# A change to a kernel

A Trainium2 kernel in Tile. Each change is traced through the code before it is run; then its result is given, and at the end why.

## The inputs

From the reference program:

~~~python
D_MODEL = 1024
BATCH = 1
SEQ = 256
DEPTH = 2
RET_HEADS = 4
RET_QK_DIM = D_MODEL // RET_HEADS
RET_V_DIM = 2 * RET_QK_DIM
RET_QK_TOTAL = RET_HEADS * RET_QK_DIM
RET_V_TOTAL = RET_HEADS * RET_V_DIM
RET_IN_COLS = 2 * RET_QK_TOTAL + 2 * RET_V_TOTAL
RET_CHUNK = 128
ROPE_BASE = 10000.0
CONV_WIDTH = 3
D_FF = 7 * D_MODEL // 2
N_EXPERTS = 8
TOP_K = 2
NORM_EPS = 1e-6
kernel_name = "hybrid_retention_shortconv_moe"
_drawn_inputs = setup_inputs
def setup_inputs(seed: int = 0) -> dict:
    key = jax.random.key(seed)
    ks = jax.random.split(key, 24)
    def w(k, shape, fan_in):
        return jax.random.normal(k, shape, jnp.float32) * (fan_in ** -0.5)
    def gain(k):
        return 1.0 + 0.02 * jax.random.normal(k, (D_MODEL,), jnp.float32)
    return {
        "x": jax.random.normal(ks[0], (BATCH, SEQ, D_MODEL), jnp.float32),
        "norm_mix0": gain(ks[1]),
        "ret_w_in": w(ks[2], (D_MODEL, RET_IN_COLS), D_MODEL),
        "ret_w_out": w(ks[3], (RET_V_TOTAL, D_MODEL), RET_V_TOTAL),
        "norm_ffn0": gain(ks[4]),
        "ffn_w_gate": w(ks[5], (D_MODEL, D_FF), D_MODEL),
        "ffn_w_up": w(ks[6], (D_MODEL, D_FF), D_MODEL),
        "ffn_w_down": w(ks[7], (D_FF, D_MODEL), D_FF),
        "norm_mix1": gain(ks[8]),
        "conv_w_in": w(ks[9], (D_MODEL, 3 * D_MODEL), D_MODEL),
        "conv_w": w(ks[10], (CONV_WIDTH, D_MODEL), CONV_WIDTH),
        "conv_w_out": w(ks[11], (D_MODEL, D_MODEL), D_MODEL),
        "norm_ffn1": gain(ks[12]),
        "moe_router": w(ks[13], (D_MODEL, N_EXPERTS), D_MODEL),
        "moe_w_gate": w(ks[14], (N_EXPERTS, D_MODEL, D_FF), D_MODEL),
        "moe_w_up": w(ks[15], (N_EXPERTS, D_MODEL, D_FF), D_MODEL),
        "moe_w_down": w(ks[16], (N_EXPERTS, D_FF, D_MODEL), D_FF),
        "norm_final": gain(ks[17]),
    }
def setup_inputs(seed=0):
    import zlib
    import numpy as np
    out = dict(_drawn_inputs(seed))
    spreads = {}
    factors = {}
    for name, (base, spread) in spreads.items():
        noise = np.random.default_rng([zlib.crc32(name.encode()), seed]).standard_normal(out[name].shape)
        drawn = base * np.exp(spread * noise) if base else spread * noise
        out[name] = __import__('jax').numpy.asarray(drawn.astype(out[name].dtype))
    for name, factor in factors.items():
        out[name] = (out[name] * factor).astype(out[name].dtype)
    return out
~~~

## The kernel

This version passes the check below. Parts that the changes do not touch are left out, as marked.

~~~python
from contextlib import ExitStack
import numpy as np
import concourse.bass as bass
import concourse.tile as tile
from concourse import mybir
F32 = mybir.dt.float32
F32R = mybir.dt.float32r
I32 = mybir.dt.int32
BF16 = mybir.dt.bfloat16
AF = mybir.ActivationFunctionType
OP = mybir.AluOpType
AX = mybir.AxisListType
P = 128
S = 256
D = 1024
NE = 8
NU = 14
EPS = 1e-6
N_DENSE = 90
N_MOE = 3 * NU * NE
NPC = N_DENSE + N_MOE
C_ID, C_COS, C_SIN, C_MASK = 0, 128, 384, 640
C_IOTA, C_LT, C_ONES, C_TRI, C_E = 2176, 2304, 2432, 2560, 2624
C_ALL = 2640
R_BUFS = 14
H_BUFS = 4
L_BUFS = 4
LA = 2
WARM = 6
WARM0 = 8
WARM2 = 3
COUNT_AT = 10
MU = 7
CAP = 96
NG = CAP // 32
def consumption_order():
    order = list(range(N_DENSE))
    for s in range(MU * NE):
        order += [N_DENSE + 6 * s + i for i in range(4)]
        if s:
            order += [N_DENSE + 6 * s - 2, N_DENSE + 6 * s - 1]
    return order + [NPC - 2, NPC - 1]
class Trunk:
    def __init__(self, ctx, tc, w, x, gT, gfin, convw, router, cst, eoh, out):
        self.ctx, self.tc, self.nc = ctx, tc, tc.nc
        self.w, self.x, self.convw, self.gfin = w, x, convw, gfin
        self.router, self.cst, self.eoh, self.out, self.gT_dram = router, cst, eoh, out, gT
        self.order = consumption_order()
        pool = lambda name, bufs, **k: ctx.enter_context(tc.tile_pool(name=name, bufs=bufs, **k))
        self.rawp = pool("raw", R_BUFS)
# ... lines 51 to 53 left out
        pool = lambda name, bufs, **k: self.dense.enter_context(tc.tile_pool(name=name, bufs=bufs, **k))
        self.hp = pool("wh", H_BUFS, side="right")
        self.lp = pool("wl", L_BUFS, side="right")
        self.accp = pool("acc", 4, space=bass.MemoryType.PSUM)
        self.psp = pool("ps", 4, space=bass.MemoryType.PSUM)
        self.raw, self.W = {}, {}
        self.extra = set()
        self.n_dma = self.n_split = 0
        self.la, self.limit = LA, 2 * N_DENSE - 1
    def moe_pools(self):
        self.dense.close()
        pool = lambda name, **k: self.ctx.enter_context(self.tc.tile_pool(name=name, reuse_waits="tile", **k))
        self.xp = pool("x", bufs=1, side="right")
        self.gup = pool("gu", bufs=4, space=bass.MemoryType.PSUM)
        self.accp = pool("macc", bufs=2, space=bass.MemoryType.PSUM)
        self.psp = pool("mps", bufs=2, space=bass.MemoryType.PSUM)
    def ps(self):
        return self.psp.tile([P, 512], F32, name="ps")
    def bank(self):
        return self.accp.tile([P, 512], F32, name="acc")
    def banks(self):
        return [[self.bank(), self.bank()] for _ in range(2)]
    def dma_next(self, t=None):
# ... lines 77 to 79 left out
        if t is None:
            t = self.rawp.tile([P, 2048], F32, name="raw")
        else:
            self.extra.add(j)
        cuts = [slice(0, 2048)]
        if j < 2:
            cuts = [slice(0, 1024), slice(1024, 2048)]
        elif j == NPC - 1:
            cuts = [slice(0, 1024), slice(1024, 2048)]
        for f in cuts:
            self.nc.sync.dma_start(t[:, f], self.w[self.order[j]][:, f])
        self.raw[j] = t
        self.n_dma += 1
    def split_next(self, later=None):
        n = self.n_split
        j, half = divmod(n, 2)
        self.W[n] = h, l = self.hp.tile([P, 1024], F32R, name="wh"), self.lp.tile([P, 1024], F32R, name="wl")
        self.n_split += 1
        r = self.raw[j][:, half * 1024:(half + 1) * 1024]
        self.nc.scalar.activation(h, r, AF.Copy)
        def rest(eng):
            eng.tensor_tensor(l, r, h.bitcast(F32), op=OP.subtract)
            if half:
                self.dma_next()
        if later is None:
            rest(self.nc.vector)
        else:
            later.append(rest)
    def ahead(self, n):
        while self.n_split <= min(n, self.limit):
            self.split_next()
    def get(self, piece, half, nk):
        n = 2 * piece + half
        self.ahead(n + self.la)
        return [t.rearrange("p (k c) -> p k c", k=nk) for t in self.W[n]]
    def mm(self, out, lhsT, rhs, start, stop):
        self.nc.tensor.matmul(out, lhsT, rhs, start=start, stop=stop)
    def split(self, h, l, src, scale=None):
        nc = self.nc
        if scale is None:
            nc.scalar.activation(h, src, AF.Copy)
            nc.vector.tensor_tensor(l, src, h.bitcast(F32), op=OP.subtract)
        else:
            nc.scalar.activation(h, src, AF.Copy, scale=scale)
            nc.vector.scalar_tensor_tensor(l, src, scale, h.bitcast(F32), op0=OP.mult, op1=OP.subtract)
    def splits(self, parts):
        nc = self.nc
        for h, l, src, scale in parts:
            nc.scalar.activation(h, src, AF.Copy, scale=scale)
        for h, l, src, scale in parts:
            nc.vector.scalar_tensor_tensor(l, src, scale, h.bitcast(F32), op0=OP.mult, op1=OP.subtract)
    def setup(self):
        nc = self.nc
        self.h = self.com.tile([P, 2, D], F32, name="h")
        self.ident = self.com.tile([P, 128], F32, name="ident")
        self.gT = self.com.tile([P, 4, 8], F32, name="gT")
        self.mhalf = self.com.tile([P, 1], F32, name="mhalf")
        nc.vector.memset(self.mhalf, -0.5)
        self.junk = self.com.tile([P, 512], BF16, name="junk")
        self.zero = self.com.tile([P, 512], BF16, name="zero")
        nc.vector.memset(self.zero, 0.0)
        nc.scalar.activation(self.junk[:, 0:1], self.mhalf, AF.Silu)
        nc.scalar.dma_start(self.ident, self.cst[:, C_ID:C_ID + 128])
        nc.scalar.dma_start(self.gT, self.gT_dram)
        for tb in range(2):
            for hf in range(2):
                f = slice(hf * 512, (hf + 1) * 512)
                nc.sync.dma_start(self.h[:, tb, f], self.x[tb * P:(tb + 1) * P, f])
            if tb == 0:
                self.dma_next()
        while self.n_dma < R_BUFS:
            self.dma_next()
        self.warm(WARM0)
    def warm(self, n):
        p = self.ps()
        for _ in range(n):
            self.nc.tensor.matmul(p, self.zero[:, 0:P], self.zero, start=True, stop=True)
    def late_setup(self):
        nc = self.nc
        self.cm = self.com.tile([P, C_ALL - C_IOTA], F32, name="cm")
        self.gR = self.com.tile([P, 8, 8], F32, name="gR")
        nc.scalar.dma_start(self.cm, self.cst[:, C_IOTA:C_ALL])
        nc.scalar.dma_start(self.gR, self.router)
    def new_xT(self):
        return [self.com.tile([P, 8, 256], F32R, name="xT", bufs=3) for _ in range(2)]
    def powr(self, out, src):
        self.nc.gpsimd.tensor_tensor(out, src, self.mhalf, op=OP.pow)
    def stats(self, tb):
        nc = self.nc
        ss = self.sm.tile([P, 4], F32, name="ss")
        for hf in range(2):
            nc.scalar.activation(self.junk, self.h[:, tb, hf * 512:(hf + 1) * 512], AF.Square,
                                 accum_out=ss[:, hf:hf + 1])
        return self.rstd(ss)
    def rstd(self, ss):
        nc = self.nc
        nc.vector.tensor_tensor(ss[:, 2:3], ss[:, 0:1], ss[:, 1:2], op=OP.add)
        nc.vector.tensor_scalar(ss[:, 2:3], ss[:, 2:3], 1.0 / D, EPS, op0=OP.mult, op1=OP.add)
        r = self.sm.tile([P, 1], F32, name="rs")
        self.powr(r, ss[:, 2:3])
        return r
    def to_T(self, n, xT, gi):
        nc = self.nc
        tb, q = divmod(n, 2)
        p = self.ps().rearrange("p (k t) -> p k t", k=4)
        for k in range(4):
            kb = 4 * q + k
            nc.tensor.transpose(p[:, k], self.h[:, tb, kb * P:(kb + 1) * P], self.ident)
        t = slice(tb * P, (tb + 1) * P)
        return lambda: self.splits([(xT[0][:, 4 * q + k, t], xT[1][:, 4 * q + k, t], p[:, k],
                                     self.gT[:, gi, 4 * q + k:4 * q + k + 1]) for k in range(4)])
    def add(self, n, accs):
        tb, hf = divmod(n, 2)
        hs = self.h[:, tb, hf * 512:(hf + 1) * 512]
        self.nc.vector.tensor_tensor(hs, hs, accs[tb][hf], op=OP.add)
    def stationary_w(self, piece, xT, early=False):
        o = self.ps().rearrange("p (j t) -> p j t", j=2)
        for j in range(2):
            W = self.get(piece, j, 8)
            for q in range(2):
                ks = range(4 * q, 4 * q + 4)
                if early:
                    todo = [(a, b, k) for a, b in ((0, 0), (0, 1), (1, 0)) for k in ks]
                else:
                    todo = [(a, 0, k) for k in ks for a in range(2)] + [(0, 1, k) for k in ks]
                for i, (a, b, k) in enumerate(todo):
                    self.mm(o[:, j], W[b][:, k], xT[a][:, k], q == 0 and i == 0, q == 1 and i == 11)
        return o
    def gate_up(self, piece, x, ntb, mid=None, steps=None, first=2):
        o = [self.ps() for _ in range(ntb)]
        def part(half, tb):
            WH, WL = self.get(piece + half // 2, half % 2, 2)
            for k in range(2):
                kb = 2 * half + k
                self.mm(o[tb], x(0, kb, tb), WH[:, k], kb == 0, False)
                self.mm(o[tb], x(1, kb, tb), WH[:, k], False, False)
            for k in range(2):
                kb = 2 * half + k
                self.mm(o[tb], x(0, kb, tb), WL[:, k], False, kb == 7)
        if steps is not None:
            self.la = min(LA, H_BUFS - 2, first)
            for i, (half, tb) in enumerate(((0, 0), (1, 0), (0, 1), (1, 1), (2, 0), (2, 1), (3, 0), (3, 1))):
                part(half, tb)
                if i in steps:
                    steps[i]()
            self.la = LA
            return o
        for half in range(4):
            for tb in range(ntb):
                part(half, tb)
            if mid is not None and half == 1:
                mid()
        return o
    ALL = ((0, 0), (0, 1), (1, 0), (1, 1))
    def rows(self, piece, y, accs, units, first, last, mid=None):
        for k in range(2):
            if k and mid is not None:
                mid()
            WH, WL = self.get(piece, k, 2)
            for tb, hf in units:
                self.mm(accs[tb][hf], y(0, k, tb), WH[:, hf], first and k == 0, False)
                self.mm(accs[tb][hf], y(1, k, tb), WH[:, hf], False, False)
            for tb, hf in units:
                self.mm(accs[tb][hf], y(0, k, tb), WL[:, hf], False, last and k == 1)
    def finish(self, piece, y, accs, trans, order=(0, 2, 1, 3), hold=1):
        self.la = 1
        ev = None
        for i, n in enumerate(order):
            self.rows(piece, y, accs, (self.ALL[n],), False, True)
            if i == 1:
                self.ahead(2 * piece + H_BUFS - 1)
            self.add(n, accs)
            if ev:
                ev()
            ev = trans(order[i - hold]) if i >= hold else None
        self.la = LA
        return ev
    def swiglu(self, pool, o, rs):
        nc = self.nc
        hs = []
        for p, r in zip(o, rs):
            sg = pool.tile([P, 256], F32, name="sg", bufs=len(o))
            nc.scalar.activation(sg, p[:, 0:256], AF.Silu, scale=r)
            h = pool.tile([P, 256], F32, name="hid", bufs=len(o))
            nc.vector.scalar_tensor_tensor(h, p[:, 256:512], r, sg, op0=OP.mult, op1=OP.mult)
            hs.append(h)
        return hs
    def hid_T(self, pool, hs, out=None):
        nc = self.nc
        ntb = len(hs)
        p = self.ps()[:, 0:ntb * 256].rearrange("p (k t) -> p k t", k=2)
        for tb in range(ntb):
            for k in range(2):
                nc.tensor.transpose(p[:, k, tb * P:(tb + 1) * P], hs[tb][:, k * P:(k + 1) * P], self.ident)
        hH, hL = out or [pool.tile([P, 2, ntb * P], F32R, name=n, bufs=ntb) for n in ("hH", "hL")]
        self.split(hH, hL, p)
        return lambda a, k, tb: (hH, hL)[a][:, k, tb * P:(tb + 1) * P]
    def retention(self, base, rp, after):
        nc = self.nc
        xT = self.new_xT()
        cs = rp.tile([P, 2, 256], F32, name="cs")
        ev = [self.to_T(n, xT, 0) for n in range(2)]
        ev[0]()
        accs = self.banks()
        cos = cs[:, 0:1].to_broadcast([P, 2, 256])
        sin = cs[:, 1:2].to_broadcast([P, 2, 256])
        rs, rsq = [], []
        def rotary(o, name):
            a = rp.tile([P, 2, 256], F32, name="tmp", bufs=2)
            b = rp.tile([P, 2, 256], F32, name="tmp", bufs=2)
            nc.vector.tensor_tensor(a, o, cos, op=OP.mult)
            nc.vector.tensor_tensor(b, o, sin, op=OP.mult)
            r = rp.tile([P, 2, 256], F32, name=name)
            nc.vector.tensor_tensor(r[:, 0], a[:, 0], b[:, 1], op=OP.subtract)
            nc.vector.tensor_tensor(r[:, 1], b[:, 0], a[:, 1], op=OP.add)
            return r
        def transpose_o(og):
            oT = self.com.tile([P, 2, 4, 256], F32R, name="xT", bufs=3)
            for tb in range(2):
                p = self.ps().rearrange("p (k t) -> p k t", k=4)
                for k in range(4):
                    nc.tensor.transpose(p[:, k], og[tb][:, k * P:(k + 1) * P], self.ident)
                f = (slice(None), slice(None), slice(tb * P, (tb + 1) * P))
                self.split(oT[:, 0][f], oT[:, 1][f], p)
            return [lambda a, k, tb, q=q: oT[:, a, 2 * q + k, tb * P:(tb + 1) * P] for q in range(2)]
        x = lambda a, kb, tb: xT[a][:, kb, tb * P:(tb + 1) * P]
        at = base
        prev = oT = None
        for hd in range(4):
            mask = rp.tile([P, 384], F32, name="mask")
            nc.scalar.dma_start(mask, self.cst[:, C_MASK + hd * 384:C_MASK + (hd + 1) * 384])
            if hd == 0:
                def step0():
                    self.to_T(2, xT, 0)()
                def step1():
                    ev[1]()
                def step3():
                    self.to_T(3, xT, 0)()
                    nc.scalar.dma_start(cs, self.cst[:, C_COS:C_COS + 512].rearrange("p (a t) -> p a t", a=2))
                vp = self.gate_up(at, x, 2, None, {0: step0, 1: step1, 3: step3}, 1)
                rs.append(self.stats(0))
                rs.append(self.stats(1))
                for r in rs:
                    r2 = self.sm.tile([P, 1], F32, name="r2")
# ... lines 324 to 326 left out
                self.late_setup()
            else:
                vp = self.gate_up(at, x, 2)
            if hd == 2:
                nc.vector.tensor_tensor(self.gR, self.gR, self.gT[:, 3, :, None].to_broadcast([P, 8, 8]),
                                        op=OP.mult)
            at += 2
            vH = rp.tile([P, 2, 512], F32R, name="vH")
            vL = rp.tile([P, 2, 512], F32R, name="vL")
            for tb in range(2):
                self.split(vH[:, tb], vL[:, tb], vp[tb], rs[tb])
            qT = rotary(self.stationary_w(at, xT), "qT")
            kT = rotary(self.stationary_w(at + 1, xT), "kT")
# ... lines 340 to 342 left out
            sH = rp.tile([P, 384], F32R, name="sH")
            sL = rp.tile([P, 384], F32R, name="sL")
            def scores():
                sp = self.ps()
                for d in range(2):
                    self.mm(sp[:, 0:256], kT[:, d, 0:P], qT[:, d], d == 0, d == 1)
                for d in range(2):
                    self.mm(sp[:, 256:384], kT[:, d, P:256], qT[:, d, P:256], d == 0, d == 1)
                sm = rp.tile([P, 384], F32, name="tmp", bufs=2)
                for tb, f in ((0, slice(0, 256)), (1, slice(256, 384))):
                    nc.vector.scalar_tensor_tensor(sm[:, f], sp[:, f], rs[tb], mask[:, f],
                                                   op0=OP.mult, op1=OP.mult)
                self.split(sH, sL, sm)
            gps = self.gate_up(at, x, 2, scores)
            at += 2
            sgs = []
            for tb in range(2):
                sg = rp.tile([P, 512], F32, name="tmp", bufs=2)
                nc.scalar.activation(sg, gps[tb], AF.Silu, scale=rs[tb])
                sgs.append(sg)
            prev = []
            for tb in range(2):
                o = self.ps()
                blocks = [(0, 0)] if tb == 0 else [(0, P), (1, 256)]
                n = len(blocks)
                for i, (jb, c) in enumerate(blocks):
                    self.mm(o, sH[:, c:c + P], vH[:, jb], i == 0, False)
                    self.mm(o, sL[:, c:c + P], vH[:, jb], False, False)
                    self.mm(o, sH[:, c:c + P], vL[:, jb], False, i == n - 1)
                ss = self.sm.tile([P, 4], F32, name="ss")
                nc.scalar.activation(self.junk, o, AF.Square, accum_out=ss[:, 0:1])
                nc.vector.tensor_scalar(ss[:, 1:2], ss[:, 0:1], rsq[tb], EPS, op0=OP.mult, op1=OP.add)
                self.powr(ss[:, 2:3], ss[:, 1:2])
                nc.vector.tensor_tensor(ss[:, 3:4], ss[:, 2:3], rs[tb], op=OP.mult)
                og = rp.tile([P, 512], F32, name="og", bufs=2)
                nc.vector.scalar_tensor_tensor(og, o, ss[:, 3:4], sgs[tb], op0=OP.mult, op1=OP.mult)
                prev.append(og)
            if hd:
                old = oT
                for q in range(2):
                    if hd == 3 and q:
                        oT = transpose_o(prev)
                    self.rows(at + q, old[q], accs, self.ALL, hd == 1 and q == 0, False)
                at += 2
        self.rows(at, oT[0], accs, self.ALL, False, False)
        return self.finish(at + 1, oT[1], accs, after)
    def ffn(self, base, fp, xT, after, ev):
        x = lambda a, kb, tb: xT[a][:, kb, tb * P:(tb + 1) * P]
        ev()
        accs = self.banks()
        at = base
        hs = rs = None
        for u in range(NU):
            box = {}
            def mid():
                if hs is not None:
                    box["T"] = self.hid_T(fp, hs)
            if u == 0:
                rs = []
                def step1():
                    self.to_T(3, xT, 1)()
                    rs.append(self.stats(0))
                o = self.gate_up(at, x, 2, None, {1: step1})
                rs.append(self.stats(1))
            else:
                o = self.gate_up(at, x, 2, mid)
            at += 2
            hs = self.swiglu(fp, o, rs)
            if u:
                def last():
                    box["last"] = self.hid_T(fp, hs)
                self.rows(at, box["T"], accs, self.ALL, u == 1, False, last if u == NU - 1 else None)
                at += 1
        return self.finish(at, box["last"], accs, after, hold=2)
    def conv(self, base, vp, xT, after, ev):
        nc = self.nc
        wc = vp.tile([P, 8, 3], F32, name="wc")
        nc.scalar.dma_start(wc, self.convw)
        late = [self.to_T(n, xT, 2) for n in (1, 3)]
        for f in [ev] + late:
            f()
        accs = self.banks()
        u = vp.tile([P, 2, 258], F32, name="u")
        nc.vector.memset(u[:, :, 0:2], 0.0)
        c = u[:, :, 2:258]
        rows = vp.tile([P, 2, 256], F32, name="rows")
        r1 = rows[:, 0:1].to_broadcast([P, 2, 256])
        r2 = rows[:, 1:2].to_broadcast([P, 2, 256])
        at = base
        y = None
        parts = lambda yT, ys: self.split(yT[0], yT[1], ys)
        of = lambda yT: lambda a, k, tb: yT[a][:, k, tb * P:(tb + 1) * P]
        for cp in range(4):
            pc = self.stationary_w(at, xT, cp == 0)
            if cp:
                parts(y, ys)
            else:
                rs = [self.stats(tb) for tb in range(2)]
                ph = self.stationary_w(at + 1, xT)
                p = self.ps()
                for tb in range(2):
                    nc.tensor.transpose(p[:, tb * P:(tb + 1) * P], rs[tb].to_broadcast([P, P]), self.ident)
                nc.scalar.activation(rows[:, 0], p[:, 0:256], AF.Copy)
                nc.scalar.activation(rows[:, 1], p[:, 0:256], AF.Square)
            nc.vector.tensor_tensor(c, pc, r2, op=OP.mult)
            if cp:
                ph = self.stationary_w(at + 1, xT)
            nc.vector.tensor_tensor(c, c, ph, op=OP.mult)
            self.ahead(2 * (at + 2) + 2)
            ys = vp.tile([P, 2, 256], F32, name="ysb")
            for j in range(2):
                cb = 2 * cp + j
                nc.vector.tensor_scalar(ys[:, j], u[:, j, 0:256], wc[:, cb, 0:1], None, op0=OP.mult)
                for i in (1, 2):
                    nc.vector.scalar_tensor_tensor(ys[:, j], u[:, j, i:i + 256], wc[:, cb, i:i + 1], ys[:, j],
                                                   op0=OP.mult, op1=OP.add)
            nc.vector.tensor_tensor(ys, ys, r1, op=OP.mult)
            pb = self.stationary_w(at + 2, xT)
            at += 3
            nc.vector.tensor_tensor(ys, ys, pb, op=OP.mult)
            if cp == 3:
                last = self.com.tile([P, 2, 2, 256], F32R, name="xT", bufs=3)
                last = [last[:, a] for a in range(2)]
                parts(last, ys)
            if cp:
                self.rows(at, of(y), accs, self.ALL, cp == 1, False)
                at += 1
            y = [vp.tile([P, 2, 256], F32R, name=n) for n in ("yH", "yL")] if cp < 3 else last
        y = of(y)
        return self.finish(at, y, accs, after, (0, 1, 2, 3))
    def plain_T(self, n):
        nc = self.nc
        if n == 0:
            self.tT = self.com.tile([P, 8, 256], F32, name="xT", bufs=3)
        tb, q = divmod(n, 2)
        p = self.ps().rearrange("p (k t) -> p k t", k=4)
        for k in range(4):
            kb = 4 * q + k
            nc.tensor.transpose(p[:, k], self.h[:, tb, kb * P:(kb + 1) * P], self.ident)
        h, tH, tL = (t[:, tb, q * 512:q * 512 + 512] for t in (self.h, self.tH, self.tL))
        def ev():
            nc.scalar.activation(self.tT[:, 4 * q:4 * q + 4, tb * P:(tb + 1) * P], p, AF.Copy)
            nc.scalar.activation(tH, h, AF.Copy)
            nc.gpsimd.tensor_tensor(tL, h, tH.bitcast(F32), op=OP.subtract)
            if n == 1:
                self.rs0 = self.stats(0)
        return ev
    def moe(self, base, ev, mp):
        nc, tc = self.nc, self.tc
        cm, gR, tT = self.cm, self.gR, self.tT
        iota, LT, ones = (cm[:, c - C_IOTA:c - C_IOTA + 128] for c in (C_IOTA, C_LT, C_ONES))
        tri = cm[:, C_TRI - C_IOTA:C_TRI - C_IOTA + 64].rearrange("p (a b) -> p a b", a=8)
        ebase = cm[:, C_E - C_IOTA:C_E - C_IOTA + 16].rearrange("p (a b) -> p a b", a=2)
        tH, tL = self.tH, self.tL
        small = lambda name, shape: mp.tile([P] + shape, F32, name=name)
        lg, sel, off, pos, gts = (small(n, [2, 8]) for n in ("lg", "sel", "off", "pos", "gts"))
        rs = []
        pl = [self.bank() for _ in range(2)]
        def logits(tb, q):
            for kb in range(4 * q, 4 * q + 4):
                self.mm(pl[tb][:, 0:8], tT[:, kb, tb * P:(tb + 1) * P], gR[:, kb], kb == 0, kb == 7)
        def select(tb):
            nc.vector.tensor_copy(lg[:, tb], pl[tb][:, 0:8])
            le = lg[:, tb, :, None].to_broadcast([P, 8, 8])
            lo = lg[:, tb, None, :].to_broadcast([P, 8, 8])
            c1 = mp.tile([P, 8, 8], F32, name="c1")
            c2 = mp.tile([P, 8, 8], F32, name="c2")
            rank = mp.tile([P, 8], F32, name="rank")
            nc.vector.tensor_tensor(c1, lo, le, op=OP.is_gt)
            nc.vector.tensor_tensor(c2, lo, le, op=OP.is_equal)
            nc.vector.tensor_tensor(c2, c2, tri, op=OP.mult)
            nc.vector.tensor_tensor(c1, c1, c2, op=OP.add)
            nc.vector.tensor_reduce(rank, c1, axis=AX.X, op=OP.add)
            nc.vector.tensor_scalar(sel[:, tb], rank, 2.0, None, op0=OP.is_lt)
        pp = self.bank()
        def positions():
            self.mm(pp[:, 8:16], LT, sel[:, 1], False, True)
            nc.vector.tensor_scalar(off, sel, -1000.0, 1000.0, op0=OP.mult, op1=OP.add)
            nc.vector.tensor_tensor(pos, off, pp[:, 0:16].rearrange("p (a b) -> p a b", a=2), op=OP.add)
        def one_hot(pr, t):
            nc.vector.tensor_tensor(t, iota[:, None, None, :].to_broadcast([P, 2, 2, P]),
                                    pos[:, :, 2 * pr:2 * pr + 2, None].to_broadcast([P, 2, 2, P]), op=OP.is_equal)
        new_oneh = lambda: mp.tile([P, 2, 2, P], F32R, name="oneh")
        PS = {0: new_oneh()}
        mx = small("mx", [2])
        ex = small("ex", [2, 8])
        def gates1():
            for tb in range(2):
                nc.vector.tensor_scalar(lg[:, tb], lg[:, tb], rs[tb], None, op0=OP.mult)
            nc.vector.tensor_reduce(mx, lg, axis=AX.X, op=OP.max)
            nc.vector.tensor_tensor(ex, lg, mx[:, :, None].to_broadcast([P, 2, 8]), op=OP.subtract)
            nc.gpsimd.tensor_tensor(ex, ebase, ex, op=OP.pow)
        def gates2():
            nc.vector.tensor_tensor(ex, ex, sel, op=OP.mult)
            nc.vector.tensor_reduce(mx, ex, axis=AX.X, op=OP.add)
            nc.vector.reciprocal(mx, mx)
            nc.vector.tensor_tensor(gts, ex, mx[:, :, None].to_broadcast([P, 2, 8]), op=OP.mult)
        fl = small("fl", [2, 8])
        fr = small("fr", [1])
        def overflow1():
            nc.vector.tensor_scalar(fl, pos, CAP - 0.5, None, op0=OP.is_gt)
            nc.vector.tensor_tensor(fl, fl, sel, op=OP.mult)
            nc.vector.tensor_reduce(fr, fl, axis=AX.XY, op=OP.add)
        def overflow2():
            p = self.ps()
            self.mm(p[:, 0:1], ones, fr, True, True)
            self.ovf = mp.tile([P, 1], I32, name="ovf")
            return lambda: nc.vector.tensor_copy(self.ovf, p[:, 0:1])
        PT, XP, GS, RR = {}, {}, {}, {}
        def gather(pr, kb, which=(0, 1)):
            a, b = which[0], which[-1] + 1
            p = self.ps()
            o = p[:, 0:(b - a) * CAP].rearrange("p (e t) -> p e t", t=CAP)
            for tb in range(2):
                for src in (tH, tL):
                    self.mm(o, src[:, tb, kb * P:(kb + 1) * P], PS[pr][:, tb, a:b, 0:CAP],
                            tb == 0 and src is tH, tb == 1 and src is tL)
            if pr not in XP:
                XP[pr] = self.xp.tile([P, 8, 2, CAP], F32, name="X", bufs=2)
            nc.vector.scalar_tensor_tensor(XP[pr][:, kb, a:b], o, self.gT[:, 3, kb:kb + 1], RR[pr][:, a:b],
                                           op0=OP.mult, op1=OP.mult)
        def row_factors(pr):
            p = self.ps()
            o = p[:, 0:2 * CAP].rearrange("p (e t) -> p e t", t=CAP)
            for tb in range(2):
                self.mm(o, rs[tb].to_broadcast([P, P]), PS[pr].bitcast(F32)[:, tb, :, 0:CAP], tb == 0, tb == 1)
            RR[pr] = mp.tile([P, 2, CAP], F32, name="rrow", bufs=2)
            nc.vector.tensor_copy(RR[pr], o)
        def slots(pr):
            t = PS[pr].bitcast(F32)
            p = self.ps()
            for i in range(2):
                for tb in range(2):
                    nc.tensor.transpose(p[:, (2 * i + tb) * P:(2 * i + tb + 1) * P], t[:, tb, i], self.ident)
            PT[pr] = mp.tile([P, 2, 2, P], F32R, name="onehT")
            nc.scalar.activation(PT[pr].rearrange("p e b t -> p (e b t)"), p, AF.Copy)
        def slot_gates(pr):
            t = PS[pr].bitcast(F32)
            p = self.ps()
            for i in range(2):
                e = 2 * pr + i
                for tb in range(2):
                    self.mm(p[:, i:i + 1], t[:, tb, i], gts[:, tb, e:e + 1], tb == 0, tb == 1)
            GS[pr] = mp.tile([P, 2], F32, name="gs", bufs=2)
            nc.vector.tensor_copy(GS[pr], p[:, 0:2])
        Y = {}
        def scale_y(e, accs):
            g = GS[e // 2][0:CAP, e % 2:e % 2 + 1]
            yH, yL = (self.xp.tile([P, D], F32R, name=n) for n in ("yH", "yL"))
            raw = self.xp.tile([P, 768], F32, name="yraw")
            q = self.xp.tile([P, 256], F32, name="yq")
# ... lines 594 to 597 left out
            for a, n, at in ((accs[0], 512, 0), (accs[1], 256, 512)):
                f = slice(at, at + n)
                self.split(yH[0:CAP, f], yL[0:CAP, f], a[0:CAP, 0:n], g)
            Y[e] = yH, yL
            def rest():
                self.split(yH[0:CAP, 768:D], yL[0:CAP, 768:D], q[0:CAP], g)
            return rest
        def scatter(e, hf, tb):
            f = slice(hf * 512, (hf + 1) * 512)
            p = self.ps()
            for a in range(2):
                self.mm(p, PT[e // 2][0:CAP, e % 2, tb], Y[e][a][0:CAP, f], a == 0, a == 1)
            nc.vector.tensor_tensor(self.h[:, tb, f], self.h[:, tb, f], p, op=OP.add)
        rs.append(self.rs0)
        logits(0, 0)
        logits(0, 1)
        last = self.plain_T(3)
        ev()
        last()
        logits(1, 0)
        select(0)
        logits(1, 1)
        for _ in range(2):
            self.dma_next(self.com.tile([P, 2048], F32, name="xT", bufs=3))
        rs.append(self.stats(1))
        select(1)
        self.mm(pp[:, 0:8], LT, sel[:, 0], True, True)
        self.mm(pp[:, 8:16], ones, sel[:, 0], True, False)
        self.warm(WARM)
        positions()
# ... lines 628 to 630 left out
        row_factors(0)
        for kb in range(8):
            gather(0, kb, (0,))
        late = {}
        def extras(s):
# ... lines 636 to 641 left out
            if s == 2:
                return {1: overflow1, 2: lambda: overflow2()()}
            if e and u in (1, 2):
                hf = u - 1
                f = {1: lambda: scatter(e - 1, hf, 0), 2: lambda: scatter(e - 1, hf, 1)}
                if u == 1:
                    f[3] = late.pop(e - 1)
                elif e % 2 and pr < 3:
                    def nxt():
                        PS[pr + 1] = new_oneh()
                        one_hot(pr + 1, PS[pr + 1])
                        row_factors(pr + 1)
                    f[3] = nxt
                return f
            if u > 2 and (e == 0 or e % 2 and pr < 3):
                a = (0, (1,)) if e == 0 else (pr + 1, (0, 1))
                f = {q: (lambda kb: lambda: gather(a[0], kb, a[1]))(2 * u - 7 + q) for q in (1, 2)}
                if e == 0 and u == 3:
                    f[3] = lambda: slots(0)
                if e == 0 and u == 4:
                    f[3] = lambda: slot_gates(0)
                return f
            if e and e % 2 == 0 and u == 5:
                return {1: lambda: slots(pr), 2: lambda: slot_gates(pr)}
            return {}
        at = base
        hid = accs = None
        for s in range(MU * NE):
            e, u = divmod(s, MU)
            hooks = extras(s)
            box = {}
            if hid is not None:
                hooks[0] = lambda: box.update(T=self.moe_hid_T(hid))
            if s == COUNT_AT:
                n_over = nc.values_load(self.ovf[0:1, 0:1], min_val=0, max_val=NE * S)
            o = self.moe_gate_up(at, XP[e // 2][:, :, e % 2], hooks)
            at += 4
            new = self.moe_swiglu(o)
            if hid is not None:
                if u == 1:
                    accs = [self.bank(), self.bank()]
                self.moe_down(at, box["T"], accs, (s - 1) % MU)
                at += 2
                if u == 0:
                    late[e - 1] = scale_y(e - 1, accs)
            hid = new
        gfin = self.com.tile([P, D], F32, name="xT", bufs=3)
        nc.sync.dma_start(gfin, bass.AP(tensor=self.gfin.tensor, offset=self.gfin.offset, ap=[[0, P], [1, D]]))
        self.moe_down(at, self.moe_hid_T(hid), accs, MU - 1)
        last = NE - 1
        rest = scale_y(last, accs)
        ss = self.sm.tile([P, 2, 2], F32, name="ss2")
        y = self.com.tile([P, 2, D], F32, name="xT", bufs=3)
        cols = [slice(hf * 512, (hf + 1) * 512) for hf in range(2)]
        def squares(hf):
            for tb in range(2):
                nc.scalar.activation(self.junk, self.h[:, tb, cols[hf]], AF.Square, accum_out=ss[:, tb, hf:hf + 1])
        for tb in range(2):
            scatter(last, 0, tb)
        squares(0)
        rest()
        for tb in range(2):
            nc.gpsimd.tensor_tensor(y[:, tb, cols[0]], self.h[:, tb, cols[0]], gfin[:, cols[0]], op=OP.mult)
        for tb in range(2):
            scatter(last, 1, tb)
        squares(1)
        r = self.sm.tile([P, 2], F32, name="rfin")
        nc.vector.tensor_tensor(r, ss[:, :, 0], ss[:, :, 1], op=OP.add)
        nc.vector.tensor_scalar(r, r, 1.0 / D, EPS, op0=OP.mult, op1=OP.add)
        nc.gpsimd.tensor_tensor(r, r, self.mhalf.to_broadcast([P, 2]), op=OP.pow)
        for tb in range(2):
# ... lines 713 to 721 left out
    def moe_piece(self, at, hook=None):
        if at not in self.extra:
            self.dma_next()
        if hook is not None:
            hook()
    def moe_gate_up(self, at, X, hooks):
        A, B = (self.gup.tile([P, 512], F32, name="gu") for _ in range(2))
# ... lines 729 to 739 left out
    def moe_swiglu(self, o):
        nc = self.nc
        sg, hid = (self.xp.tile([P, NG, P], F32, name=n, bufs=2) for n in ("sg", "hid"))
        for p, f in zip(o, (slice(0, 2), slice(2, 3))):
            nc.scalar.activation(sg[:, f], p[:, :, 0], AF.Silu)
            nc.vector.tensor_tensor(hid[:, f], p[:, :, 1], sg[:, f], op=OP.mult)
        return hid
    def moe_hid_T(self, hid):
        p = self.ps()[:, 0:NG * P].rearrange("p (g t) -> p g t", g=NG)
        for g in range(NG):
            self.nc.tensor.transpose(p[:, g], hid[:, g], self.ident)
        T = self.xp.tile([P, NG, P], F32, name="hT", bufs=2)
        self.nc.scalar.activation(T, p, AF.Copy)
        return T
# ... lines 754 to 766 left out
    def fallback(self, n, mp, pos, gts, rs, tH, tL, iota):
        nc, tc = self.nc, self.tc
        wm = self.w[N_DENSE:NPC].rearrange("(e k) p c -> e k p c", e=NE)
        with tc.If(n > 0):
            for low in range(CAP, S, P):
                self.over(low, wm, mp, pos, gts, rs, tH, tL, iota)
            gf = self.com.tile([P, D], F32, name="xT", bufs=3)
            nc.sync.dma_start(gf, bass.AP(tensor=self.gfin.tensor, offset=self.gfin.offset, ap=[[0, P], [1, D]]))
            for tb in range(2):
                r = self.stats(tb)
                y = self.com.tile([P, D], F32, name="xT", bufs=3)
                nc.vector.scalar_tensor_tensor(y, self.h[:, tb], r, gf, op0=OP.mult, op1=OP.mult)
                nc.sync.dma_start(self.out[tb * P:(tb + 1) * P], y)
    def over(self, low, wm, mp, pos, gts, rs, tH, tL, iota):
        nc, tc = self.nc, self.tc
        with tc.For_i(0, NE, 1) as e:
            oh = mp.tile([P, 2, 8], F32, name="oh")
            for tb in range(2):
                nc.gpsimd.dma_start(oh[:, tb], self.eoh[bass.ds(e, 1)].rearrange("a p c -> p (a c)"))
            col = mp.tile([P, 2, 2], F32, name="col")
            for i, src in enumerate((pos, gts)):
                m = mp.tile([P, 2, 8], F32, name="colm")
# ... lines 789 to 791 left out
            one = mp.tile([P, 2, P], F32, name="oneh")
            for tb in range(2):
                nc.vector.tensor_scalar(one[:, tb], iota, col[:, 0, tb:tb + 1], None, op0=OP.is_equal)
            xT = self.com.tile([P, 16, P], F32, name="xT", bufs=3)
# ... lines 796 to 813 left out
            gs = mp.tile([P, 2], F32, name="gs", bufs=2)
            nc.vector.tensor_copy(gs, pg[:, 0:2])
            acc = [self.bank(), self.bank()]
            wt = self.com.tile([P, 2048], F32, name="xT", bufs=3)
            hid = self.com.tile([P, 2, 512], F32, name="xT", bufs=3)
            def piece(k):
                nc.sync.dma_start(wt, wm[bass.ds(e, 1), k].rearrange("a p c -> p (a c)"))
                return wt
            for u in range(MU):
                o = [self.gup.tile([P, 512], F32, name="gu") for _ in range(2)]
# ... lines 824 to 849 left out
    def run(self):
        tc = self.tc
        self.setup()
        xT = {}
        def after(gi):
            def f(n):
                if gi not in xT:
                    xT[gi] = self.new_xT()
                return self.to_T(n, xT[gi], gi)
            return f
        pool = lambda name: tc.tile_pool(name=name, bufs=1, reuse_waits="tile")
# ... lines 861 to 865 left out
        self.tH, self.tL = (tp.tile([P, 2, D], F32R, name=n) for n in ("tH", "tL"))
# ... lines 867 to 869 left out
def body(ctx, tc, *args):
    t = Trunk(ctx, tc, *args)
    ctx.enter_context(tc.manual_schedule())
    t.run()
# ... lines 874 to 885 left out
        at = C_MASK + hd * 384
# ... lines 887 to 897 left out
def pack(ret_w_in, ret_w_out, ffn_w_gate, ffn_w_up, ffn_w_down, conv_w_in, conv_w_out,
# ... lines 899 to 901 left out
    def put(m, nkb):
        w[n[0]].reshape(P, nkb, 2048 // nkb)[:] = m.reshape(nkb, P, 2048 // nkb).transpose(1, 0, 2)
        n[0] += 1
    def put2(m):
        w[n[0]].reshape(P, 2, 8, P)[:] = m.reshape(8, P, 2, P).transpose(1, 2, 0, 3)
        n[0] += 1
    for hd in range(5):
# ... lines 909 to 915 left out
        if hd:
            for q in range(2):
                r = (hd - 1) * 512 + q * 256
                put(ret_w_out[r:r + 256], 2)
    def gate_up(g, u, k):
        for q in range(2):
            t = w[n[0]].reshape(P, 4, 2, 256)
            for i, m in enumerate((g, u)):
                t[:, :, i] = m[q * 512:(q + 1) * 512, k * 256:(k + 1) * 256].reshape(4, P, 256).transpose(1, 0, 2)
            n[0] += 1
# ... lines 926 to 948 left out
def kernel(**inputs):
# ... lines 950 to 965 left out
    aps = [nc.dram_tensor("in_" + k, v.shape, F32, kind="ExternalInput").ap() for k, v in ins.items()]
    out = nc.dram_tensor("out_0", (S, D), F32, kind="ExternalOutput").ap()
# ... lines 968 to 972 left out
~~~

## The check

Each version is built for the chip and then run in the instruction-level simulator with its race detector on. The run must end, and the outputs must be finite and agree with the reference within bounds. A version can fail by a data race, a semaphore race, a deadlock, NaN or inf, wrong values, a read of memory that it has not written, or a refusal by the build. The simulator fills memory that was never written with NaN and refuses most reads of bytes that still belong to an earlier tile. Tile gives a tile its slot at its first write; tiles of one tag take their slots in the order in which the code first writes them, while other ready work may be reordered; a deadlock over slots is found when the kernel is built.

## Change 1, to the kernel above

~~~diff
--- before.py
+++ after.py
@@ -159,7 +159,6 @@
         self.cm = self.com.tile([P, C_ALL - C_IOTA], F32, name="cm")
         self.gR = self.com.tile([P, 8, 8], F32, name="gR")
         nc.scalar.dma_start(self.cm, self.cst[:, C_IOTA:C_ALL])
-        nc.scalar.dma_start(self.gR, self.router)
     def new_xT(self):
         return [self.com.tile([P, 8, 256], F32R, name="xT", bufs=3) for _ in range(2)]
     def powr(self, out, src):
@@ -188,10 +187,13 @@
         t = slice(tb * P, (tb + 1) * P)
         return lambda: self.splits([(xT[0][:, 4 * q + k, t], xT[1][:, 4 * q + k, t], p[:, k],
                                      self.gT[:, gi, 4 * q + k:4 * q + k + 1]) for k in range(4)])
-    def add(self, n, accs):
+    def add(self, n, accs, scale=None):
         tb, hf = divmod(n, 2)
         hs = self.h[:, tb, hf * 512:(hf + 1) * 512]
-        self.nc.vector.tensor_tensor(hs, hs, accs[tb][hf], op=OP.add)
+        if scale is None:
+            self.nc.vector.tensor_tensor(hs, hs, accs[tb][hf], op=OP.add)
+        else:
+            self.nc.vector.scalar_tensor_tensor(hs, accs[tb][hf], scale[tb], hs, op0=OP.mult, op1=OP.add)
     def stationary_w(self, piece, xT, early=False):
         o = self.ps().rearrange("p (j t) -> p j t", j=2)
         for j in range(2):
@@ -241,14 +243,14 @@
                 self.mm(accs[tb][hf], y(1, k, tb), WH[:, hf], False, False)
             for tb, hf in units:
                 self.mm(accs[tb][hf], y(0, k, tb), WL[:, hf], False, last and k == 1)
-    def finish(self, piece, y, accs, trans, order=(0, 2, 1, 3), hold=1):
+    def finish(self, piece, y, accs, trans, order=(0, 2, 1, 3), hold=1, scale=None):
         self.la = 1
         ev = None
         for i, n in enumerate(order):
             self.rows(piece, y, accs, (self.ALL[n],), False, True)
             if i == 1:
                 self.ahead(2 * piece + H_BUFS - 1)
-            self.add(n, accs)
+            self.add(n, accs, scale)
             if ev:
                 ev()
             ev = trans(order[i - hold]) if i >= hold else None
@@ -387,33 +389,56 @@
         self.rows(at, oT[0], accs, self.ALL, False, False)
         return self.finish(at + 1, oT[1], accs, after)
     def ffn(self, base, fp, xT, after, ev):
-        x = lambda a, kb, tb: xT[a][:, kb, tb * P:(tb + 1) * P]
+        nc = self.nc
         ev()
         accs = self.banks()
         at = base
-        hs = rs = None
-        for u in range(NU):
-            box = {}
-            def mid():
-                if hs is not None:
-                    box["T"] = self.hid_T(fp, hs)
-            if u == 0:
-                rs = []
-                def step1():
+        rows = fp.tile([P, 256], F32, name="rows")
+        rbc = rows[:, None, :].to_broadcast([P, 2, 256])
+        rs = []
+        def gate_up(piece, u, first):
+            g, up = [self.ps().rearrange("p (j t) -> p j t", j=2) for _ in range(2)]
+            outs = [g[:, 0], g[:, 1], up[:, 0], up[:, 1]]
+            for half in range(4):
+                W = self.get(piece + half // 2, half % 2, 2)
+                for k in range(2):
+                    kb = 2 * half + k
+                    for j, o in enumerate(outs):
+                        f = slice(j * P, (j + 1) * P)
+                        for a, b in ((0, 0), (1, 0), (0, 1)):
+                            self.mm(o, W[b][:, k, f], xT[a][:, kb], kb == 0 and j % 2 == 0 and a + b == 0,
+                                    kb == 7 and j % 2 == 1 and b == 1)
+                if first and half == 0:
                     self.to_T(3, xT, 1)()
                     rs.append(self.stats(0))
-                o = self.gate_up(at, x, 2, None, {1: step1})
+            return g, up
+        def hidden(g, u):
+            gs = fp.tile([P, 2, 256], F32, name="gs", bufs=2)
+            nc.vector.tensor_tensor(gs, g, rbc, op=OP.mult)
+            nc.scalar.activation(gs, gs, AF.Silu)
+            hid = fp.tile([P, 2, 256], F32, name="hid", bufs=2)
+            nc.vector.tensor_tensor(hid, u, gs, op=OP.mult)
+            t = [fp.tile([P, 2, 256], F32R, name=n, bufs=2) for n in ("hH", "hL")]
+            self.split(t[0], t[1], hid)
+            return lambda a, k, tb: t[a][:, k, tb * P:(tb + 1) * P]
+        T = None
+        self.la = min(LA, H_BUFS - 2, 2)
+        for u in range(NU):
+            o = gate_up(at, u, u == 0)
+            at += 2
+            if u == 0:
+                self.la = LA
                 rs.append(self.stats(1))
-            else:
-                o = self.gate_up(at, x, 2, mid)
-            at += 2
-            hs = self.swiglu(fp, o, rs)
+                p = self.ps()
+                for tb in range(2):
+                    nc.tensor.transpose(p[:, tb * P:(tb + 1) * P], rs[tb].to_broadcast([P, P]), self.ident)
+                nc.scalar.activation(rows, p[:, 0:256], AF.Copy)
+            new = hidden(*o)
             if u:
-                def last():
-                    box["last"] = self.hid_T(fp, hs)
-                self.rows(at, box["T"], accs, self.ALL, u == 1, False, last if u == NU - 1 else None)
+                self.rows(at, T, accs, self.ALL, u == 1, False)
                 at += 1
-        return self.finish(at, box["last"], accs, after, hold=2)
+            T = new
+        return self.finish(at, T, accs, after, hold=2, scale=rs)
     def conv(self, base, vp, xT, after, ev):
         nc = self.nc
         wc = vp.tile([P, 8, 3], F32, name="wc")
~~~

### Trace

1. The hunks in order.
- `late_setup`: removes `nc.scalar.dma_start(self.gR, self.router)`; the tile `gR` [128, 8, 8] stays allocated.
- `add`: gains `scale`; when given, a `scalar_tensor_tensor` reads `accs[tb][hf]` (PSUM), `scale[tb]` and `hs`, and writes `hs`.
- `finish`: passes `scale` on to `add`.
- `ffn`: new tile `rows` [128, 256]; a local `gate_up` with the weights stationary and `xT[a][:, kb]` moving, into two `ps` banks; `to_T(3, xT, 1)` moves after half 0; `rs` is transposed into `rows`; `hidden` uses tags `gs`, `hid`, `hH`, `hL` with `bufs=2`; `finish` gets `scale=rs`.

2. Who writes `gR` before its first read? The printed uses of the name, in program order:
- `self.gR = self.com.tile([P, 8, 8], F32, name="gR")` in `late_setup`, called at `hd == 0` of `retention`. This allocates and writes nothing.
- At `hd == 2`: `nc.vector.tensor_tensor(self.gR, self.gR, self.gT[:, 3, :, None].to_broadcast([P, 8, 8]), op=OP.mult)`. It reads all 64 floats, 256 bytes per partition.
- In `moe`, `logits` reads `gR[:, kb]` as the moving operand.

The removed DMA was the only printed writer ahead of the multiply, and `self.router` now has no printed reader. The diff adds no load elsewhere.

Lines 324 to 326 come before `self.late_setup()`, so `self.gR` does not exist there. Lines 340 to 342 of `retention` are left out and are not guessed at.

On the printed lines the multiply at `hd == 2` is both the first read and the first write of `gR`. Its input is whatever the slot held: never-written bytes, or bytes of an earlier tile. This happens on every schedule, and it happens in layer 0, before `ffn` runs. The removed DMA also takes along its completion wait on the VectorE multiply.

3. Who writes `xT` before the new `gate_up` reads it? `retention` ends with `finish(at + 1, oT[1], accs, after)`, with order (0, 2, 1, 3) and `hold=1`.
- i=0: no transpose.
- i=1: `trans(0)`.
- i=2: ev of 0 runs, `trans(2)`.
- i=3: ev of 2 runs, `trans(1)`, returned.

`ffn` starts with `ev()`, so parts 0, 2 and 1 are written. `to_T` has `tb, q = divmod(n, 2)`, so part 0 is tb 0, kb 0..3; part 2 is tb 1, kb 0..3; part 1 is tb 0, kb 4..7; part 3 is tb 1, kb 4..7.

The new matmuls read `xT[a][:, kb]` across all 256 tokens. Half 0 reads kb 0, 1 and half 1 reads kb 2, 3, both covered by parts 0 and 2. Half 2 reads kb 4, 5 and needs part 3, which `if first and half == 0: self.to_T(3, xT, 1)()` writes earlier. Every read has its writer.

4. Do the four outputs map to the right weight columns? `pack.gate_up` lays a piece out as `reshape(P, 4, 2, 256)`: four kb, then gate or up, then 256 columns. A half of 1024 floats holds two kb of 512 columns, and `get(..., 2)` yields [128, 2, 512]. `f = slice(j*P, (j+1)*P)` gives j=0, 1 for gate columns 0..255 and j=2, 3 for up columns. `outs = [g[:, 0], g[:, 1], up[:, 0], up[:, 1]]` matches. The stationary operand is [128, 128], the moving one [128, 256], the output 256 fp32 columns inside one bank. The three products are WH·xH, WH·xL and WL·xH, as before.

5. Two accumulation groups share each bank: does a start clear the other's bits? `start` is `kb == 0 and j % 2 == 0 and a + b == 0`.
- kb 0, j 0, (0,0): start on bank g, writes columns 0..255.
- kb 0, j 1, (0,0): no start, columns 256..511.
- j 2 and j 3 repeat this on bank `up`.
- kb 3: no flags, all add.
- kb 7, j 1 and j 3, (0,1): stop.

The Trainium skill, "PSUM — Partial Sum Buffer", states that a first matmul clears the written-bits of the whole bank on the quadrants it writes, and that a later group on disjoint columns then finds its bits clear and overwrites. Its warning concerns disjoint partitions; here all 128 partitions are written and the columns are disjoint. One start per bank leaves both sums intact.

6. Can the four `ps` slots deadlock? At u=0 the first writes go: the bank of part 1 (released once `ev()` has split it), g, `up`, the bank of `to_T(3)`, then the `rs` transpose bank `p`. The `to_T(3)` bank is freed by its own splits, which need nothing later. At `p` only g and `up` are held, so a slot is free.

At u=1 the new g and `up` need two slots while the old pair waits for `hidden(0)`. That needs `rows`, which needs `p` copied out. All of it is written earlier in program order and depends on nothing from u=1. For u=7 and u=13 at most two pairs are live, four banks. No cycle forms.

7. The `bufs=2` tags. At trip u, `hidden` writes hH/hL number u while `T` (number u−1) waits for `self.rows`. Number u takes the slot of u−2, whose readers ran in trip u−1. At the end `finish` reads number 13. `gs` and `hid` are consumed within the trip.

In `gate_up` and in the `rows` calls of the trips, the weight halves are each read completely before the next `get`. With `LA = 2`, half n+2 needs the slot of n−2 among `H_BUFS = 4`, already consumed. The piece count is 14·2 + 13 + 1 = 42, unchanged.

8. The arithmetic. `rows` holds rstd per token on every partition, written by `activation(rows, p[:, 0:256], AF.Copy)` before `hidden(0)` reads `rbc`. `gs = silu(g·rstd)` and `hid = up·gs`, which lacks the rstd on `up`. The down projection is linear and `accs[tb][hf]` has tokens on partitions, so `accs * rs[tb] + hs` in `add` supplies it. `hH[:, k, tb*P:...]` has hidden units on partitions, the layout `hid_T` produced, so `rows` contracts correctly.

9. Legality of new operands. `tensor_tensor(gs, g, rbc)`, `tensor_tensor(hid, u, gs)` and the scaled `add` are on VectorE with one PSUM tensor input each, which is the limit the same PSUM page gives. All start at partition 0. GpSimd gets no PSUM operand.

10. Lifetime of `rs` and space. The two `rs` tiles now live until `finish`; no `stats` call allocates another `rs` in between within `ffn`. The `sm` pool's definition is left out. The `ffn` pool held sg 2, hid 2, hH 4 and hL 4 KiB per partition, 12 KiB. It now holds rows 1, gs 4, hid 4, hH 4 and hL 4, 17 KiB. The total cannot be formed because some of the pools in `__init__` and `run` are left out; a refusal for space stays possible and would come first.

11. Weighing. The `ffn` rewrite closes at each place tested. The certain fault is step 2: the VectorE multiply at `hd == 2` reads `gR` with no printed writer. A space refusal at build is only possible. NaN in the router logits would come later as a consequence, if the read itself were let through. The forecast is a failure at that read of unwritten memory.

Verdict before the run: it reads memory that it has not written, or goes out of bounds (chance of passing: 3 in 100).

### Result

The version read memory that it had not written, or went out of bounds.

~~~text
RuntimeError: Attempt to read data for sbuf tensor gR_292 (id: 49) accessed memory that's uninitialized
~~~

## Trying a fix

Step 2 found this fault. The tensor `gR_292` of the message is the tile `gR` from `late_setup`, and the uninitialized read is the multiply at `hd == 2`. A repair has to supply the router weights before that multiply; the deleted line in `late_setup` is the place, since the tile is allocated there and the rewrite of `ffn` never needed its removal.

~~~diff
--- before.py
+++ after.py
@@ -160,4 +160,5 @@
         self.gR = self.com.tile([P, 8, 8], F32, name="gR")
         nc.scalar.dma_start(self.cm, self.cst[:, C_IOTA:C_ALL])
+        nc.scalar.dma_start(self.gR, self.router)
     def new_xT(self):
         return [self.com.tile([P, 8, 256], F32R, name="xT", bufs=3) for _ in range(2)]
~~~

The restored load writes all 64 floats of `gR` per partition before the multiply reads them, and Tile adds the wait. It brings back only what the passing kernel had. The remaining risk is in the `ffn` rewrite, which the first fault hid: values there were only traced in steps 3 to 10. The build already accepted its space and slots, so a pass is likely. Chance of passing: 91 in 100.

The patched version passed the check.

The pass confirms that the restored load supplies `gR` and that the whole `ffn` rewrite meets the check; the patched version was not run on a chip. The patch cures the fault. It gives up only the deletion of the load, and the order it brings back is the wait that the multiply needs. The message names a tensor and no instruction, so that the multiply is the reader follows from program order in the printed code.

## Why change 1 failed

The rule that decides the case is that a tile needs a writer before its first read: `tile()` only declares the tile and writes nothing. The missing writer comes from the code, the refusal of the read from the message. In the passing kernel the same multiply was protected by the router load.

The result on a chip would be wrong too (not run): the code shows that without the load `logits` multiplies `tT` by leftover SBUF contents, scaled by the gain at `hd == 2`, instead of the scaled router weights, so expert selection and gates do not follow the reference.

The trace in hindsight. Step 2 decided it. It left the omitted lines of `retention` open; the first run shows that they do not fill `gR` in time. Step 10 rested on omitted pool definitions: both versions were built and ran, so the growth from 12 to 17 KiB fits.

The trace named no second fault, and none showed. The patched version keeps the whole `ffn` rewrite, and its pass agrees with steps 3 to 9 and with the lifetime of `rs` in step 10, as far as the simulator goes; it settles nothing about the chip.

To carry over. When a diff deletes a write into a tile whose allocation stays, such as a `dma_start`, list the remaining uses of that tile in program order and check that every byte read has a writer before its first read. An in-place operation reads before it writes, so it does not count as that writer.
